# A change to a kernel

A Trainium2 kernel in raw Bass. Each change is traced through the code before it is run; then its result is given, and at the end why.

## The inputs

From the reference program:

~~~python
D_MODEL = 2048
BATCH = 1
SEQ = 512
DEPTH = 1
CHUNK = 64
QBLK = 128
N_MIXERS = 3
EPS = 1e-6
MLA_HEADS = 16
MLA_Q_LORA = 512
MLA_KV_LORA = 512
MLA_NOPE = 128
MLA_ROPE = 64
MLA_V = 128
ROPE_THETA = 10000.0
CONV_WIDTH = 3
SSM_D_INNER = 2 * D_MODEL
SSM_HEAD_DIM = 64
SSM_HEADS = SSM_D_INNER // SSM_HEAD_DIM
SSM_GROUPS = 8
SSM_STATE = 128
SSM_CONV = 4
SSM_CONV_DIM = SSM_D_INNER + 2 * SSM_GROUPS * SSM_STATE
SSM_IN_DIM = 2 * SSM_D_INNER + 2 * SSM_GROUPS * SSM_STATE + SSM_HEADS
MLP_HIDDEN = 4 * D_MODEL
N_MLA_LAYERS = len(range(0, DEPTH, N_MIXERS))
N_CONV_LAYERS = len(range(1, DEPTH, N_MIXERS))
N_SSM_LAYERS = len(range(2, DEPTH, N_MIXERS))
kernel_name = "hybrid_mla_shortconv_ssd_trunk"
~~~

The reference program's inputs, by name, type and shape:

~~~text
x: float32 [1, 512, 2048]
c: float32 [1, 2048]
positions: int32 [1, 512]
ada_w: float32 [1, 2, 2048, 6144]
ada_b: float32 [1, 2, 6144]
norm_pre: float32 [1, 2, 2048]
norm_post: float32 [1, 2, 2048]
mla_w_down: float32 [1, 2048, 1088]
mla_q_norm: float32 [1, 512]
mla_w_uq: float32 [1, 512, 3072]
mla_kv_norm: float32 [1, 512]
mla_w_ukv: float32 [1, 512, 4096]
mla_w_o: float32 [1, 2048, 2048]
conv_w_in: float32 [0, 2048, 6144]
conv_w: float32 [0, 3, 2048]
conv_w_out: float32 [0, 2048, 2048]
ssm_w_in: float32 [0, 2048, 10304]
ssm_conv_w: float32 [0, 4, 6144]
ssm_conv_b: float32 [0, 6144]
ssm_dt_bias: float32 [0, 64]
ssm_a_log: float32 [0, 64]
ssm_d: float32 [0, 64]
ssm_norm: float32 [0, 4096]
ssm_w_out: float32 [0, 4096, 2048]
mlp_up: float32 [1, 2048, 8192]
mlp_down: float32 [1, 8192, 2048]
~~~

## The kernel

This version passes the check below. Parts that the changes do not touch are left out, as marked.

~~~python
from contextlib import ExitStack
import concourse.bass as bass
from concourse import mybir
F32 = mybir.dt.float32
F32R = mybir.dt.float32r
I32 = mybir.dt.int32
ALU = mybir.AluOpType
ACT = mybir.ActivationFunctionType
AX_X = mybir.AxisListType.X
P = 128
D = 2048
KT = D // P
TOK = 512
TT = TOK // P
LORA = 512
LT = LORA // P
HEADS = 16
# ... lines 18 to 23 left out
PAIRS = HEADS // 2
HIDDEN = 4 * D
CH = 512
CHUNKS = HIDDEN // CH
SCALE = float(QD) ** -0.5
# ... lines 29 to 32 left out
UNIT = 2048
# ... lines 34 to 37 left out
U_MLP = 12 + 4 * (PAIRS - 1) + 2
# ... lines 39 to 48 left out
S_QN, S_KN, S_QR, S_V, S_PT, S_AO = (0, 2), (4, 6), (8, 9), (10, 12), (14, 18), (22, 24)
S_AT = [(3, 384), (4, 0), (3, 0), (2, 0)]
P_AT = [0, 128, 384, 768]
ROPE_A, ROPE_B = 1280, 1792
# ... lines 53 to 56 left out
def trunk(nc, x, c, positions, ada_w, ada_b, norm_pre, norm_post, w_down, q_norm, w_uq, kv_norm,
# ... lines 58 to 61 left out
    def sem(name):
        return ctx.enter_context(nc.semaphore(name))
    big = sb("big", [P, 32, 512], F32R)
    y = sb("y", [P, TT, D])
    lat = sb("lat", [P, 2, 8, 512], F32R)
    raw = sb("raw", [P, 2, UNIT])
    split = sb("split", [P, 2, 2, UNIT], F32R)
    ada = sb("ada", [P, 2, UNIT])
    scr = sb("scr", [P, 5 * 512])
    krope = sb("krope", [P, 2, 2, 512], F32R)
# ... lines 72 to 81 left out
    four = sb("four", [P, 4, KT])
    stat = sb("stat", [P, 96])
    ps = ctx.enter_context(nc.psum_tensor("ps", [P, 8, 512], F32))
    x1_dram = nc.dram_tensor("x1_scratch", [TOK, D], F32, kind="Internal").ap()
    row_dram = nc.dram_tensor("row_scratch", [4, D], F32, kind="Internal").ap()
    par_full = sem("par_full")
    x_full = [sem(f"x_full{t}") for t in range(TT)]
    q_full = sem("q_full")
    raw_full = [sem(f"raw_full{s}") for s in range(2)]
    ada_full = [sem(f"ada_full{s}") for s in range(3)]
    consts = sem("consts")
    ones_done = sem("ones_done")
    hi_done, lo_done, unit_used = sem("hi_done"), sem("lo_done"), sem("unit_used")
    ada_step = sem("ada_step")
    col_ps, col_saved = sem("col_ps"), sem("col_saved")
    par_ps, par_cols = sem("par_ps"), sem("par_cols")
    dve_own = sem("dve_own")
    c_exp = sem("c_exp")
    ss_done, var_done, sd_done, xn_done = sem("ss_done"), sem("var_done"), sem("sd_done"), sem("xn_done")
    xt_ps, xt_out = sem("xt_ps"), sem("xt_out")
    mod_done, h_hi, h_lo = sem("mod_done"), sem("h_hi"), sem("h_lo")
    down_ps, lat_out, sq_sum, lat_sum = (sem(n) for n in ("down_ps", "lat_out", "sq_sum", "lat_sum"))
    lat_var, lat_sd, lat_mul, lat_hi, lat_lo = (sem(n) for n in ("lat_var", "lat_sd", "lat_mul", "lat_hi", "lat_lo"))
    ang_done, trig_done = sem("ang_done"), sem("trig_done")
    kr_ps, kr_rot, kr_hi, kr_lo = sem("kr_ps"), sem("kr_rot"), sem("kr_hi"), sem("kr_lo")
    y_zero = sem("y_zero")
    pj_ps, pj_hi, pj_lo, q_rot = sem("pj_ps"), sem("pj_hi"), sem("pj_lo"), sem("q_rot")
    s_ps, s_max, nbias, s_exp, p_norm = (sem(n) for n in ("s_ps", "s_max", "nbias", "s_exp", "p_norm"))
    t_ps, t_hi, t_lo, pv_ps, ao_hi, ao_lo = (sem(n) for n in ("t_ps", "t_hi", "t_lo", "pv_ps", "ao_hi", "ao_lo"))
    wo_ps, wo_added = sem("wo_ps"), sem("wo_added")
    four_done, four_ps, four_out, four_put = (sem(n) for n in ("four_done", "four_ps", "four_out", "four_put"))
# ... lines 113 to 119 stand in the diff
    up_ps, act_relu, act_sq, hid_hi, hid_lo = (sem(n) for n in ("up_ps", "act_relu", "act_sq", "hid_hi", "hid_lo"))
    dn_ps, dn_added = sem("dn_ps"), sem("dn_added")
    blk_sq, blk_gate, last_gate = sem("blk_sq"), sem("blk_gate"), sem("last_gate")
    out_done, out_put = sem("out_done"), sem("out_put")
    x2 = x.rearrange("b s d -> (b s) d")
# ... lines 125 to 128 left out
    def rows(w, r0, n, c0, cols):
        return w[r0:r0 + n * P, c0:c0 + cols].rearrange("(k p) n -> p k n", p=P)
# ... lines 131 to 134 left out
    def product(o, st, mv, first, last):
        nc.tensor.matmul(o, st[0], mv[1], start=first, stop=False)
        nc.tensor.matmul(o, st[0], mv[0], start=False, stop=False)
        return nc.tensor.matmul(o, st[1], mv[0], start=False, stop=last)
    def h_of(k):
# ... lines 140 to 147 stand in the diff
        return [stat[:, 32 + 16 * i + q:33 + 16 * i + q] for i in range(3)]
    def x1_again(t):
        return big[:, 4 * t:4 * t + 4, :].rearrange("p k n -> p (k n)").bitcast(F32)
    def ada_slot(s):
        return ada[:, s, :] if s < 2 else scr[:, 512:512 + UNIT]
# ... lines 153 to 161 left out
    def raw_count(u, slot):
        n = 8 * (u - slot) + 16
        if slot == 0 and not (isinstance(u, int) and u < U_ATT):
            n -= 16 * (PAIRS + 1)
# ... lines 166 to 168 left out
    def lat_square(n):
        return y[:, 2, n * 512:(n + 1) * 512] if n < 4 else ada[:, 1, (n - 4) * 512:(n - 3) * 512]
    def lat_row(i, j):
        return y[:, 3, (2 * i + j) * 512:(2 * i + j + 1) * 512]
    def v_view(i):
        return big[:, S_V[i]:S_V[i] + 2, :].rearrange("p s (t n) -> p (s t) n", t=2)
# ... lines 175 to 177 left out
    def _(sp):
        def unit(u, src_list, slot, full=None):
            if not isinstance(u, int) or u >= 2:
                sp.wait_ge(lo_done, u - 1)
            for dst, src in src_list:
                sp.dma_start(dst, src).then_inc(full or raw_full[slot], 16)
        def ada_unit(m, slot, src, ring=2):
            if not isinstance(m, int):
                sp.wait_ge(ada_step, 4 * (m - 1))
            elif m == 2:
                sp.wait_ge(ang_done, 1)
            elif m >= ring:
                sp.wait_ge(ada_step, 4 * (m + 1 - ring))
            sp.dma_start(ada_slot(slot).rearrange("p (k n) -> p k n", k=4), src).then_inc(ada_full[slot], 16)
        b_rows = ada_b.rearrange("l s (r e) -> (l s r) e", e=P)
        sp.dma_start(scr[0:KT, P:2 * P], c.rearrange("b (r e) -> (b r) e", e=P)).then_inc(par_full, 16)
        sp.dma_start(scr[0:N_B, 0:P], b_rows).then_inc(par_full, 16)
        o = KT
        for a, n in ((norm_pre.rearrange("l s (r e) -> (l s r) e", e=P), 2 * KT),
# ... lines 197 to 199 left out
            sp.dma_start(scr[o:o + n, P:2 * P], a).then_inc(par_full, 16)
            o += n
        sp.dma_start(stat[:, 0:1], inv_freq).then_inc(par_full, 16)
        sp.dma_start(scr[:, 512:1024].bitcast(I32), positions.broadcast_to([P, TOK])).then_inc(par_full, 16)
        for t in range(TT):
            sp.dma_start(y[:, t, :], x2[t * P:(t + 1) * P, :]).then_inc(x_full[t], 16)
# ... lines 206 to 215 left out
        def ada_two(p, a):
            for i in (0, 1):
                if a < 4:
                    src = ada_w[0, 1][(a + i) * 512:(a + i + 1) * 512, bass.ds(p * 512, 512)]
                else:
                    layer, col = p // (PAIRS // 2), 2 * D + (p % (PAIRS // 2)) * 512
                    src = ada_w[0][bass.ds(layer, 1), (a + i - 4) * 512:(a + i - 3) * 512, bass.ds(col, 512)]
                    src = src.rearrange("s r n -> (s r) n")
                if isinstance(p, int) and p == 0 and a + i == 1:
                    sp.wait_ge(lat_lo, 8)
                ada_unit(32 + 8 * p + a + i, i, src.rearrange("(k p) n -> p k n", p=P))
        def pair_units(p, before=None):
            u = u_pair(p)
            first = isinstance(p, int) and p == 0
            q_src = w_q[:, bass.ds(p * (2 * QD), 2 * QD)].rearrange("(k p) n -> p k n", p=P)
            kv_col = 0 if first else (before * 2 + 2) * KVD
            kv_src = w_kv[:, bass.ds(kv_col, 2 * KVD)].rearrange("(k p) n -> p k n", p=P)
            q_dst = raw_of(0, 4, 2 * QD)
# ... lines 234 to 241 left out
            if not first:
# ... lines 243 to 245 left out
            if not first:
# ... lines 247 to 249 left out
            if not first:
# ... lines 251 to 253 left out
        with sp.Fori(0, PAIRS - 1) as before:
            pair_units(before + 1, before)
        last = rows(w_out, (PAIRS - 1) * 256, 2, 0, D)
        cuts = [(k, a, b) for k in (0, 1) for a, b in ((0, 512), (512, 768), (768, 1024))]
        unit(U_MLP - 2, [(raw_of(0, 2, 1024)[:, k, a:b], last[:, k, a:b]) for k, a, b in cuts], 0, q_full)
        ada_two(PAIRS - 1, 6)
        unit(U_MLP - 1, [(raw_of(1, 2, 1024), last[:, :, 1024:])], 1)
        def row(i):
            sp.dma_start(row_at[i], row_dram[i:i + 1, :].broadcast_to([P, D])).then_inc(row_full[i], 16)
        def up_unit(c, kk):
            src = up[kk * 512:(kk + 1) * 512, bass.ds(c * CH, CH)]
            unit(U_MLP + 8 * c + kk, [(raw_of(kk, 4, 512), src.rearrange("(k p) n -> p k n", p=P))], kk % 2)
        def down_unit(c, n):
            src = dn[bass.ds(c * CH, CH), n * 512:(n + 1) * 512]
            unit(U_MLP + 8 * c + 4 + n, [(raw_of(n, 4, 512), src.rearrange("(k p) n -> p k n", p=P))], n % 2)
        up_unit(0, 0)
        sp.wait_ge(four_out, 1)
        sp.dma_start(row_dram.rearrange("s (k e) -> (s k) e", e=P), acc[0:4 * KT, 0, 0:P]).then_inc(four_put, 16)
        sp.dma_start(res_tile(0), x2[0:P, :]).then_inc(res_full[0], 16)
        sp.wait_ge(four_put, 16)
        row(0)
# ... lines 275 to 281 stand in the diff
            if t + 2 < TT:
                sp.dma_start(res_tile(t), x2[(t + 2) * P:(t + 3) * P, :]).then_inc(res_full[t % 2], 16)
            if t == 0:
                up_unit(0, 1)
        row(3)
# ... lines 287 to 290 left out
        with sp.Fori(1, CHUNKS) as c_:
# ... lines 292 to 295 left out
        sp.wait_ge(up_ps, 4 * CHUNKS)
        for t in range(TT):
            sp.wait_ge(x1_put[t], 16)
            sp.dma_start(x1_again(t), x1_dram[t * P:(t + 1) * P, :]).then_inc(x1_full[t], 16)
        for t in range(TT):
            for i, (a, b) in enumerate(((0, D - CH), (D - CH, D))):
                sp.wait_ge(out_done, 2 * t + i + 1)
                sp.dma_start(out2[t * P:(t + 1) * P, a:b], y[:, t, a:b]).then_inc(out_put, 16)
        sp.wait_ge(out_put, 16 * 2 * TT)
    @block.gpsimd
    def _(pool):
        G = nc.gpsimd
# ... lines 308 to 310 left out
        nc.gpsimd.memset(krope[:].bitcast(F32), 0.0).then_inc(consts, 1)
# ... lines 312 to 316 left out
        def lo(u, slot, words=UNIT):
            pool.wait_ge(hi_done, u + 1)
            nc.gpsimd.tensor_tensor(split[:, slot, 1, :words], raw[:, slot, :words],
                                    split[:, slot, 0, :words].bitcast(F32), ALU.subtract).then_inc(lo_done, 1)
        def lo_parts(u, parts):
            pool.wait_ge(hi_done, u + 1)
            for r, s in parts:
                op = nc.gpsimd.tensor_tensor(s[1], r, s[0].bitcast(F32), ALU.subtract)
            op.then_inc(lo_done, 1)
        for kk in range(4):
            lo(U_A[kk], 0)
            lo(U_B[kk], 1, 4 * 384)
            for k in range(4 * kk, 4 * kk + 4):
                pool.wait_ge(h_hi, k + 1)
# ... lines 331 to 348 stand in the diff
            for j in range(4):
# ... lines 350 to 367 stand in the diff
            G.memset(y[:, t, :], 0.0).then_inc(y_zero, 1)
        for j in range(2, 8):
            lo(U_MLP + j, j % 2)
        with pool.Fori(1, CHUNKS) as c_:
            for j in range(8):
                lo(U_MLP + 8 * c_ + j, j % 2)
        pool.wait_ge(row_full[3], 16)
        for t in range(TT):
            pool.wait_ge(dn_added, 16 * (CHUNKS - 1) + 12 + t + 1)
            G.tensor_tensor(scr[:, t * 512:(t + 1) * 512], y[:, t, D - 512:D], row_at[3][:, D - 512:D],
                            ALU.mult).then_inc(last_gate, 1)
    @block.scalar
    def _(act):
        def unit_hi(u, slot, used=None, count=None, parts=None, full=None, words=UNIT):
            act.wait_ge(*(full or (raw_full[slot], raw_count(u, slot))))
            if used is not None:
                act.wait_ge(used, count)
            for r, s in parts or [(raw[:, slot, :words], [split[:, slot, 0, :words]])]:
                op = nc.scalar.activation(s[0], r, ACT.Copy)
            op.then_inc(hi_done, 1)
        act.wait_ge(par_cols, 1)
        nc.scalar.activation(csil[:, 1, :], pcol[:, C_C:C_C + KT], ACT.Exp, scale=-1.0).then_inc(c_exp, 1)
        def row_root(stage, t):
            total, root, _ = stat_cols(stage, t)
            q = STATS.index((stage, t))
            squares = krope[:].rearrange("p a b n -> p (a b n)")
            nc.scalar.activation(squares, y[:, t, :], ACT.Square, accum_out=total).then_inc(ss_done, 1)
            act.wait_ge(ss_done, TT + q + 1)
            nc.scalar.activation(root, total, ACT.Sqrt, bias=eps_col, scale=1.0 / D).then_inc(sd_done, 1)
        for t in range(TT):
            act.wait_ge(x_full[t], 16)
            squares = big[:, 4 * t:4 * t + 4, :].rearrange("p s n -> p (s n)")
# ... lines 400 to 402 left out
        for k in range(KT):
            act.wait_ge(xt_ps, k + 1)
            nc.scalar.activation(xt_view[:, k], ps[:, k % 4, :].rearrange("p (t c) -> p t c", t=TT),
                                 ACT.Copy).then_inc(xt_out, 1)
# ... lines 407 to 409 left out
        for kk in range(4):
            for u in (U_A[kk], U_B[kk]):
                words = 4 * 512 if u % 2 == 0 else 4 * 384
                if u < 2:
                    unit_hi(u, u % 2, words=words)
                else:
                    unit_hi(u, u % 2, unit_used, u - 1, words=words)
            for k in range(4 * kk, 4 * kk + 4):
                act.wait_ge(mod_done, k + 1)
                nc.scalar.activation(big[:, k, :].rearrange("p (t c) -> p t c", t=TT), xt_view[:, k],
                                     ACT.Copy).then_inc(h_hi, 1)
        def latent_out(n, b):
            act.wait_ge(down_ps, n + 1)
            nc.scalar.activation(lat_tile(n), ps[:, b, :], ACT.Copy)
            nc.scalar.activation(lat_square(n), ps[:, b, :], ACT.Square).then_inc(lat_out, 1)
        def latent_root(i):
            act.wait_ge(lat_var, i + 1)
            nc.scalar.activation(lat_row(i, 0), lat_row(i, 0), ACT.Sqrt).then_inc(lat_sd, 1)
        def latent_hi(i):
            for n in range(4 * i, 4 * i + 4):
                act.wait_ge(lat_mul, n + 1)
                nc.scalar.activation(lat[:, 0, n, :], lat_square(n), ACT.Copy).then_inc(lat_hi, 1)
        for n in range(4):
            latent_out(n, n)
        unit_hi(U_C[0], 0, down_ps, 4, c_parts(0))
        for n in range(4, 7):
            latent_out(n, n)
        unit_hi(U_C[1], 1, down_ps, 7, c_parts(1))
        latent_root(0)
        unit_hi(10, 0, unit_used, 7, full=(q_full, 16 * Q_PARTS))
        latent_hi(0)
        latent_out(7, 0)
        latent_root(1)
        act.wait_ge(kr_rot, 1)
# ... lines 444 to 451 stand in the diff
        def pair(p):
            first = isinstance(p, int) and p == 0
            u = u_pair(p)
# ... lines 455 to 464 stand in the diff
                unit_hi(u + 2, 0, pj_ps, 7 * p + 3, full=(raw_full[0], 16 * (5 + p)))
            def exps(hd):
                n = 2 * p + hd
                act.wait_ge(nbias, n + 1)
                if not (first and hd == 0):
                    act.wait_ge(t_ps, n)
                for i in range(TT):
                    b, o = S_AT[i]
                    ln = (i + 1) * P
                    op = nc.scalar.activation(scr[:, P_AT[i]:P_AT[i] + ln], ps[:, b, o:o + ln], ACT.Exp,
                                              bias=stat[:, 12 + i:13 + i], scale=SCALE,
                                              accum_out=stat[:, 16 + i:17 + i])
                op.then_inc(s_exp, 1)
            def turned_hi(hd):
                n = 2 * p + hd
                act.wait_ge(t_ps, n + 1)
                if not (first and hd == 0):
                    act.wait_ge(pv_ps, n)
                for i in T_ORDER:
                    dst = big[:, S_PT[0]:S_PT[0] + i + 1, i * P:(i + 1) * P]
                    b, o = t_at(i, hd)
                    src = ps[:, b, o:o + (i + 1) * P].rearrange("p (j c) -> p j c", c=P)
                    nc.scalar.activation(dst, src, ACT.Copy).then_inc(t_hi, 1)
            exps(0)
            proj_hi(5, v_view(0)[:, 0:2], ps[:, 5, :].rearrange("p (t n) -> p t n", t=2))
            proj_hi(6, v_view(0)[:, 2:4], ps[:, 6, :].rearrange("p (t n) -> p t n", t=2))
            if not first:
                unit_hi(u + 3, 1, pj_ps, 7 * p + 7)
            turned_hi(0)
            exps(1)
            if first:
                unit_hi(12, 0, pj_ps, 3, full=(q_full, 16 * Q_PARTS * 2))
            else:
                unit_hi(u + 4, 0, wo_ps, 16 * (p - 1) + 8, full=(q_full, 16 * Q_PARTS * (p + 2)))
            turned_hi(1)
            act.wait_ge(pv_ps, 2 * p + 2)
            for hd in (0, 1):
                nc.scalar.activation(big[:, S_AO[0] + hd, :], ps[:, (7, 4)[hd], :], ACT.Copy).then_inc(ao_hi, 1)
            if first:
                unit_hi(13, 1, pj_ps, 7)
            else:
                unit_hi(u + 5, 1, wo_ps, 16 * p)
        pair(0)
        with act.Fori(1, PAIRS) as p:
            pair(p)
# ... lines 510 to 517 stand in the diff
            else:
                act.wait_ge(res_added[t], 1)
            row_root(stage, t)
# ... lines 521 to 529 stand in the diff
            m = 4 * n + t
            act.wait_ge(dn_added, 16 * (CHUNKS - 1) + m + 1)
            if m >= 4:
                act.wait_ge(blk_sq, m - 3)
            nc.scalar.activation(krope[:, t // 2, t % 2, :], y[:, t, n * 512:(n + 1) * 512], ACT.Square,
                                 accum_out=stat[:, 80 + 4 * t + n:81 + 4 * t + n]).then_inc(blk_sq, 1)
        def mlp(c_, last=False):
            u = U_MLP + 8 * c_
            for j in range(2, 5):
                unit_hi(u + j, j % 2, unit_used, 7 + 3 * c_ + j - 1)
            for j in range(4):
# ... lines 541 to 544 left out
                nc.scalar.activation(scr[:, (j % 2) * 512:(j % 2 + 1) * 512], ps[:, j, :],
                                     ACT.Relu).then_inc(act_relu, 1)
                act.wait_ge(act_relu, n + 1)
                nc.scalar.activation(lat[:, 0, j, :], scr[:, (j % 2) * 512:(j % 2 + 1) * 512],
                                     ACT.Square).then_inc(hid_hi, 1)
            unit_hi(u + 5, 1, up_ps, 4 * c_ + 4)
            for n in range(4):
                if n in (1, 2):
                    unit_hi(u + 5 + n, (5 + n) % 2, dn_ps, 16 * c_ + 4 * n)
                for t in range(TT) if last else ():
                    block_square(n, t)
                    if n == 3:
                        total, root, _ = stat_cols(3, t)
                        act.wait_ge(ss_done, TT + 8 + t + 1)
                        nc.scalar.activation(root, total, ACT.Sqrt, bias=eps_col, scale=1.0 / D).then_inc(sd_done, 1)
        mlp(0)
        def next_up(c_):
            for j in (0, 1):
                unit_hi(U_MLP + 8 * c_ + j, j, dn_ps, 16 * (c_ - 1) + 12 + 4 * j)
# ... lines 564 to 569 left out
    def _(dve):
        own = [0]
        def link(op):
            own[0] += 1
            op.then_inc(dve_own, 1)
            dve.wait_ge(dve_own, own[0])
        V = nc.vector
# ... lines 577 to 602 left out
        V.tensor_scalar(stat[:, 8:12], stat[:, 4:8], 1.0 / D, EPS, ALU.mult, ALU.add).then_inc(var_done, 1)
# ... lines 604 to 607 left out
        def ada_steps(chunk0, s0, s1):
            for s in range(s0, s1):
                k, row, which = s % 4, s % 16, s // 16
                if isinstance(chunk0, int) and chunk0 < 8:
                    m = 4 * chunk0 + s // 4
                    slot, full = m % 3, m // 3 + 1
                else:
                    slot, full = (s // 4) % 2, 2 * chunk0 - 16 + 11 + s // 8 + 1
                cols = ada_slot(slot)[:, k * 512:(k + 1) * 512]
                if k == 0:
                    dve.wait_ge(ada_full[slot], 16 * full)
                if row == 0:
                    if not (isinstance(chunk0, int) and chunk0 == 0):
                        dve.wait_ge(col_ps, chunk0 + which - 1)
                    op = V.tensor_scalar(acc[:, which, :], cols, csil[:, 0, 0:1], None, ALU.mult)
                else:
                    dve.wait_ge(ada_step, 16 * chunk0 + s)
                    op = V.scalar_tensor_tensor(out=acc[:, which, :], in0=cols, scalar=csil[:, 0, row:row + 1],
                                                in1=acc[:, which, :], op0=ALU.mult, op1=ALU.add)
                op.then_inc(ada_step, 1)
        for kk in range(4):
            cols = slice(4 * kk, 4 * kk + 4)
            ada_steps(2 * kk, 0, 32)
            dve.wait_ge(col_ps, 2 * kk + 2)
            V.tensor_tensor(mod[:, 0, cols], ps[:, 7, 0:4], pcol[:, C_B + 4 * kk:C_B + 4 * kk + 4], ALU.add)
            link(V.tensor_tensor(mod[:, 1, cols], ps[:, 7, 4:8],
                                 pcol[:, C_B + KT + 4 * kk:C_B + KT + 4 * kk + 4], ALU.add))
            V.scalar_tensor_tensor(out=mod[:, 1, cols], in0=mod[:, 1, cols], scalar=1.0,
                                   in1=pcol[:, C_PRE + 4 * kk:C_PRE + 4 * kk + 4], op0=ALU.add,
                                   op1=ALU.mult).then_inc(col_saved, 2)
            dve.wait_ge(col_saved, 2 * kk + 2)
            for k in range(4 * kk, 4 * kk + 4):
                dve.wait_ge(xt_out, k + 1)
                V.tensor_scalar(xt_view[:, k], xt_view[:, k], mod[:, 1, k:k + 1], mod[:, 0, k:k + 1],
                                ALU.mult, ALU.add).then_inc(mod_done, 1)
        def latent_square_sum(i):
            first = lat_square(4 * i)
            for n in range(4 * i + 1, 4 * i + 4):
                dve.wait_ge(lat_out, n + 1)
                op = V.tensor_tensor(first, first, lat_square(n), ALU.add)
                if n == 4 * i + 3:
                    op.then_inc(sq_sum, 1)
                else:
                    link(op)
        def latent(i, gcol):
            dve.wait_ge(lat_sum, i + 1)
            V.tensor_scalar(lat_row(i, 0), ps[:, 7, :], 1.0 / LORA, EPS, ALU.mult, ALU.add).then_inc(lat_var, 1)
            dve.wait_ge(lat_sd, i + 1)
            link(V.reciprocal(lat_row(i, 1), lat_row(i, 0)))
            for n in range(4 * i, 4 * i + 4):
# ... lines 658 to 665 stand in the diff
        latent_square_sum(0)
        latent(0, C_QN)
# ... lines 668 to 685 stand in the diff
            V.tensor_copy(sums[:, 1, bass.ds(col, 4)], ps[:, 5, 0:4]).then_inc(col_saved, 1)
        def pair(p):
            first = isinstance(p, int) and p == 0
            m0 = 8 + 2 * p
# ... lines 690 to 711 stand in the diff
                dve.wait_ge(s_ps, 2 * p + hd + 1)
                for i in range(TT):
                    b, o = S_AT[i]
                    op = V.reduce_max(stat[:, 8 + i:9 + i], ps[:, b, o:o + (i + 1) * P], AX_X)
                mine(op, 2 + 2 * hd)
                V.tensor_scalar(stat[:, 12:16], stat[:, 8:12], -SCALE, None, ALU.mult).then_inc(nbias, 1)
            def normed(hd):
                dve.wait_ge(s_exp, 2 * p + hd + 1)
                mine(V.reciprocal(stat[:, 20:24], stat[:, 16:20]), 3 + 2 * hd)
                for i in range(TT):
                    pr = scr[:, P_AT[i]:P_AT[i] + (i + 1) * P]
                    op = V.tensor_scalar(pr, pr, stat[:, 20 + i:21 + i], None, ALU.mult)
                op.then_inc(p_norm, 1)
            def turned_lo(hd):
                for n, i in enumerate(T_ORDER):
                    dve.wait_ge(t_hi, 8 * p + 4 * hd + max(n + 1, 2))
                    dst, hi = (big[:, s:s + i + 1, i * P:(i + 1) * P] for s in (S_PT[1], S_PT[0]))
                    b, o = t_at(i, hd)
                    src = ps[:, b, o:o + (i + 1) * P].rearrange("p (j c) -> p j c", c=P)
                    op = V.tensor_tensor(dst, src, hi.bitcast(F32), ALU.subtract)
                op.then_inc(t_lo, 1)
            def drains(n, steps):
                for t in range(TT):
# ... lines 735 to 747 stand in the diff
            maxima(1)
            drains(1, 16)
            normed(1)
            dve.wait_ge(col_ps, 8 + 2 * p + 1)
            V.tensor_copy(sums[:, 0, bass.ds(4 * p, 4)], ps[:, 5, 0:4]).then_inc(col_saved, 1)
# ... lines 753 to 755 left out
            ada_steps(m0, 28, 29)
            for hd in (0, 1):
                dve.wait_ge(ao_hi, 2 * p + hd + 1)
                V.tensor_tensor(big[:, S_AO[1] + hd, :], ps[:, (7, 4)[hd], :], big[:, S_AO[0] + hd, :].bitcast(F32),
                                ALU.subtract).then_inc(ao_lo, 1)
            ada_steps(m0, 29, 32)
        def wo_add(q, m, order=None):
            n, t = divmod(m, TT)
            b = m % 2 if order is None else order % 4
            order = m if order is None else order
            dst = y[:, t, n * 512:(n + 1) * 512]
            dve.wait_ge(wo_ps, 16 * q + order + 1)
            V.tensor_tensor(dst, dst, ps[:, b, :], ALU.add).then_inc(wo_added, 1)
        pair(0)
        dve.wait_ge(y_zero, TT)
        with dve.Fori(1, PAIRS) as p:
            pair(p)
        own[0] += 5 * PAIRS
        def wo_adds(a, b):
            for order in range(a, b):
                t, n = LAST_WO[order]
                wo_add(PAIRS - 1, 4 * n + t, order)
        wo_adds(0, 2)
        gate_sums(4 * PAIRS - 4, 8 + 2 * PAIRS)
        dve.wait_ge(col_saved, 8 + 2 * PAIRS)
        link(V.tensor_tensor(four[:, 2, :], sums[:, 0, 0:KT], pcol[:, C_B + 48:C_B + 48 + KT], ALU.add))
        link(V.tensor_tensor(four[:, 1, :], sums[:, 0, KT:], pcol[:, C_B + 64:C_B + 64 + KT], ALU.add))
        link(V.scalar_tensor_tensor(out=four[:, 1, :], in0=four[:, 1, :], scalar=1.0,
                                    in1=pcol[:, C_PRE + KT:C_PRE + 2 * KT], op0=ALU.add, op1=ALU.mult))
        for s in (0, 1):
            b0 = C_B + 48 * s + 32
            link(V.tensor_tensor(four[:, 3 * s, :], sums[:, 1, s * KT:(s + 1) * KT], pcol[:, b0:b0 + KT], ALU.add))
            op = V.tensor_tensor(four[:, 3 * s, :], four[:, 3 * s, :],
# ... lines 789 to 793 left out
        def rstd(stage, t):
            _, root, one = stat_cols(stage, t)
            dve.wait_ge(sd_done, 2 + STATS.index((stage, t)))
            link(V.reciprocal(one, root))
            return one
        def residual(t):
            one = rstd(1, t)
# ... lines 801 to 807 stand in the diff
        def gained(t):
            one = rstd(2, t)
            dve.wait_ge(row_full[1], 16)
            dve.wait_ge(x1_put[t], 16)
            V.scalar_tensor_tensor(out=y[:, t, :], in0=y[:, t, :], scalar=one, in1=row_at[1],
                                   op0=ALU.mult, op1=ALU.mult).then_inc(h_mul, 1)
# ... lines 814 to 839 stand in the diff
        def block(m):
            n, t = divmod(m, TT)
            return y[:, t, n * 512:(n + 1) * 512]
        def gated(m):
            n = m // TT
            dve.wait_ge(blk_sq, m + 1)
            V.tensor_tensor(block(m), block(m), row_at[3][:, n * 512:(n + 1) * 512], ALU.mult).then_inc(blk_gate, 1)
        def out_tile(t, part):
# ... lines 848 to 855 left out
            else:
                dve.wait_ge(last_gate, t + 1)
                z, a, b = scr[:, t * 512:(t + 1) * 512], D - 512, D
            V.scalar_tensor_tensor(out=y[:, t, a:b], in0=z, scalar=one, in1=x1_again(t)[:, a:b],
                                   op0=ALU.mult, op1=ALU.add).then_inc(out_done, 1)
        def mlp(c_, last=False):
            for j in range(4):
                n = 4 * c_ + j
                r = scr[:, (j % 2) * 512:(j % 2 + 1) * 512]
                s = scr[:, (2 + j % 2) * 512:(3 + j % 2) * 512]
# ... lines 866 to 869 left out
                V.tensor_tensor(lat[:, 1, j, :], s, lat[:, 0, j, :].bitcast(F32),
                                ALU.subtract).then_inc(hid_lo, 1)
            if last:
                dve.wait_ge(row_full[3], 16)
            for m in range(16):
                t = m % TT
                dve.wait_ge(dn_ps, 16 * c_ + m + 1)
                V.tensor_tensor(block(m), block(m), ps[:, 4 + t, :], ALU.add).then_inc(dn_added, 1)
# ... lines 878 to 891 left out
    def _(pe):
# ... lines 893 to 896 left out
        nc.tensor.transpose(ps[:, 7, N_B:N_PC], scr[0:n2, P:2 * P], ident[0:n2, 0:n2]).then_inc(par_ps, 1)
# ... lines 898 to 912 left out
        for kk in range(4):
# ... lines 914 to 919 left out
            for u, tiles in ((U_A[kk], range(0, 4)), (U_B[kk], range(4, 7))):
                pe.wait_ge(lo_done, u + 1)
                w = halves(u % 2, 4, 512 if tiles[0] == 0 else 384)
                for k in range(4):
                    if tiles[0] == 0:
                        pe.wait_ge(h_lo, 4 * kk + k + 1)
# ... lines 926 to 936 left out
        def latent_sum(i):
            pe.wait_ge(sq_sum, i + 1)
            nc.tensor.matmul(ps[:, 7, :], ones[:], lat_square(4 * i), start=True, stop=True).then_inc(lat_sum, 1)
# ... lines 940 to 957 left out
        def wo_tile(q, m, w, at=None):
# ... lines 959 to 962 left out
            elif at:
                pe.wait_ge(pj_lo, 7 * PAIRS)
                pe.wait_ge(s_exp, 2 * PAIRS)
# ... lines 966 to 968 left out
            for k in (0, 1):
                st = [big[:, S_AO[i] + k, t * P:(t + 1) * P] for i in (0, 1)]
                mv = [v[:, k, (n % 2) * 512:(n % 2 + 1) * 512] for v in w]
                op = product(ps[:, m % banks, :], st, mv, k == 0, k == 1)
            op.then_inc(wo_ps, 1)
        def pair(p):
            first = isinstance(p, int) and p == 0
# ... lines 976 to 978 left out
            def proj(k, b, w_cols, w, base):
                for kt in range(4):
                    op = product(ps[:, b, :], [w_cols(v[:, kt, :]) for v in w],
                                 (lat[:, 0, base + kt, :], lat[:, 1, base + kt, :]), kt == 0, kt == 3)
# ... lines 983 to 985 left out
            if first:
                pe.wait_ge(lat_lo, 4)
# ... lines 988 to 991 left out
            if first:
# ... lines 993 to 996 left out
            proj(1, 0, lambda v: v[:, P:2 * P], wq, 0)
            if not first:
                col_sum(7 + 2 * p, 1, 5, 0)
            proj(2, 1, lambda v: v[:, 2 * P:3 * P], wq, 0)
            pe.wait_ge(lo_done, u + 2)
            pe.wait_ge(pj_lo, 7 * p + 2)
            if first:
                pe.wait_ge(lat_lo, 8)
            proj(3, 0, lambda v: v[:, 0:NOPE], wkv, 4)
            pe.wait_ge(pj_lo, 7 * p + 3)
            proj(4, 1, lambda v: v[:, KVD:KVD + NOPE], wkv, 4)
            def scores(hd):
                pe.wait_ge(pj_lo, 7 * p + 4 + hd)
                if first and hd == 0:
                    pe.wait_ge(kr_lo, 1)
                if hd == 1:
                    pe.wait_ge(s_exp, 2 * p + 1)
                elif not first:
                    pe.wait_ge(s_exp, 2 * p)
                    pe.wait_ge(ao_lo, 2 * p)
                for i in range(TT):
# ... lines 1018 to 1020 left out
                    st = [big[:, s + hd, q] for s in S_QN]
                    mv = [big[:, s + hd, 0:ln] for s in S_KN]
                    product(ps[:, b, o:o + ln], st, mv, True, False)
                    nc.tensor.matmul(ps[:, b, o + i * P:o + ln], mask_u[:], mask_v[:], start=False, stop=False)
                    op = product(ps[:, b, o:o + ln], [big[:, s, q] for s in S_QR],
                                 [krope[:, hd, s, 0:ln] for s in (0, 1)], False, True)
                op.then_inc(s_ps, 1)
            def values():
                for t in range(TT):
                    b, o = 5 + t // 2, (t % 2) * 256
                    if t == 0 and first:
# ... lines 1032 to 1035 left out
                    for kt in range(4):
                        st = [lat[:, i, 4 + kt, t * P:(t + 1) * P] for i in (0, 1)]
# ... lines 1038 to 1041 left out
            def turn(hd):
# ... lines 1043 to 1046 left out
                else:
                    pe.wait_ge(pj_lo, 7 * p + 7)
                    if not first:
                        pe.wait_ge(ao_lo, 2 * p)
                for i in T_ORDER:
                    b, o = t_at(i, hd)
                    for j in range(i + 1):
                        src = scr[:, P_AT[i] + j * P:P_AT[i] + (j + 1) * P]
                        op = nc.tensor.transpose(ps[:, b, o + j * P:o + (j + 1) * P], src, ident[:])
                op.then_inc(t_ps, 1)
            def weighted(hd):
# ... lines 1058 to 1060 left out
                for j in range(TT):
                    st = [v_view(i)[:, j, hd * VDIM:(hd + 1) * VDIM] for i in (0, 1)]
                    mv = [big[:, S_PT[i] + j, j * P:TOK] for i in (0, 1)]
# ... lines 1064 to 1071 left out
            if not first:
# ... lines 1073 to 1077 left out
            if not first:
# ... lines 1079 to 1081 left out
            if not first:
# ... lines 1083 to 1085 left out
            if not first:
# ... lines 1087 to 1089 left out
        with pe.Fori(1, PAIRS) as p:
            pair(p)
        pe.wait_ge(lo_done, U_MLP - 1)
        pe.wait_ge(ao_lo, 2 * PAIRS)
        w_two = [halves(s, 2, 1024) for s in (0, 1)]
        for order, (t, n) in enumerate(LAST_WO):
            if order == 4:
                pe.wait_ge(lo_done, U_MLP)
            wo_tile(PAIRS - 1, order, w_two[n // 2], (n, t))
            if order == 1:
                col_sum(7 + 2 * PAIRS, 1, 5, 0)
            if order == 3:
                pe.wait_ge(four_done, 1)
# ... lines 1103 to 1109 stand in the diff
                pe.wait_ge(ao_lo, 2 * PAIRS)
                pe.wait_ge(four_out, 1)
            for g in range(4):
                for k in range(4 * g, 4 * g + 4):
                    op = nc.tensor.transpose(ps[:, 4 + g, (k % 4) * P:(k % 4 + 1) * P],
                                             y[:, t, k * P:(k + 1) * P], ident[:])
                op.then_inc(xt_ps, 1)
# ... lines 1117 to 1128 left out
        def mlp(c_):
            first = isinstance(c_, int)
            u = U_MLP + 8 * c_
            for kk in range(4):
                if kk == 0 and not first:
                    pe.wait_ge(act_sq, 4 * c_)
                    pe.wait_ge(hid_hi, 4 * c_)
                if first and kk < 2:
# ... lines 1137 to 1139 left out
            for n in range(4):
# ... lines 1141 to 1144 left out
                for k, t in order:
                    if n == 0 and t == 0:
                        pe.wait_ge(hid_lo, 4 * c_ + k + 1)
                    if k == 0 and not (first and n == 0):
                        pe.wait_ge(dn_added, 16 * c_ + 4 * n - 4 + t + 1)
                    st = [lat[:, i, k, t * P:(t + 1) * P] for i in (0, 1)]
                    op = product(ps[:, 4 + t, :], st, [v[:, k, :] for v in w], k == 0, k == 3)
                    if k == 3:
# ... lines 1153 to 1164 stand in the diff
            mlp(c_)
    ctx.close()
_INS = ["x", "c", "positions", "ada_w", "ada_b", "norm_pre", "norm_post", "mla_w_down", "mla_q_norm",
        "mla_w_uq", "mla_kv_norm", "mla_w_ukv", "mla_w_o", "mlp_up", "mlp_down"]
def kernel(**inputs):
# ... lines 1170 to 1185 left out
~~~

## The check

Each version is built for the chip and then run in the instruction-level simulator with its race detector on. The run must end, and the outputs must be finite and agree with the reference within bounds. A version can fail by a data race, a semaphore race, a deadlock, NaN or inf, wrong values, a read of memory that it has not written, or a refusal by the build. The simulator fills memory that was never written with NaN and refuses most reads of bytes that still belong to an earlier tile. The race detector takes semaphore waits and drains, with what follows from them, as order. Queue order serves between TensorE's matmuls and transposes, except in the row-tile case below; on another engine it does not order a compute instruction's write after an earlier compute instruction's read, whatever the distance. It also counts as data races, when nothing orders them, two engines on one PSUM bank and 32-partition quadrant, reads included; two matmuls from different row tiles of one tiling mode into one bank and quadrant; and two Pool instructions in which different Q7 cores both read or both write the same 16 partitions, the cores being counted from each operand's start partition. A wait on an engine's compute instruction covers its earlier compute instructions. Most reads of SBUF or PSUM bytes last written under another tensor's name are refused, padding included.

## Change 1, to the kernel above

~~~diff
--- before.py
+++ after.py
@@ -113,7 +113,6 @@
     row_full = [sem(f"row_full{i}") for i in range(4)]
     res_full = [sem(f"res_full{s}") for s in range(2)]
     res_mul, h_mul = sem("res_mul"), sem("h_mul")
-    h_add = [sem(f"h_add{t}") for t in range(TT)]
     res_added = [sem(f"res_added{t}") for t in range(TT)]
     x1_put = [sem(f"x1_put{t}") for t in range(TT)]
     x1_full = [sem(f"x1_full{t}") for t in range(TT)]
@@ -140,8 +139,7 @@
         return big[:, k, :], big[:, 16 + k, :]
     def res_tile(t):
         return ada[:, 1, :] if t % 2 == 0 else scr[:, 0:D]
-    lat_rows = [lat[:, 0, 4 * i:4 * i + 4, :].rearrange("p k n -> p (k n)").bitcast(F32) for i in (0, 1)]
-    row_at = [ada[:, 0, :], lat_rows[0], lat_rows[1], ada[:, 0, :]]
+    row_at = {0: ada[:, 0, :], 1: lat[:, 0, 0:4, :].rearrange("p k n -> p (k n)").bitcast(F32), 3: ada[:, 0, :]}
     STATS = [(1, 0), (1, 1), (1, 2), (2, 0), (1, 3), (2, 1), (2, 2), (2, 3)] + [(3, t) for t in range(TT)]
     def stat_cols(stage, t):
         q = STATS.index((stage, t))
@@ -275,7 +273,6 @@
         sp.wait_ge(t_ps, 2 * PAIRS)
         sp.dma_start(res_tile(1), x2[P:2 * P, :]).then_inc(res_full[1], 16)
         row(1)
-        row(2)
         for t in range(TT):
             sp.wait_ge(res_added[t], 1)
             sp.dma_start(x1_dram[t * P:(t + 1) * P, :], y[:, t, :]).then_inc(x1_put[t], 16)
@@ -331,18 +328,16 @@
                 G.tensor_tensor(big[:, 16 + k, :].rearrange("p (t c) -> p t c", t=TT), xt_view[:, k],
                                 big[:, k, :].bitcast(F32).rearrange("p (t c) -> p t c", t=TT),
                                 ALU.subtract).then_inc(h_lo, 1)
-        def latent_lo(i):
-            for n in range(4 * i, 4 * i + 4):
-                pool.wait_ge(lat_hi, n + 1)
-                G.tensor_tensor(lat[:, 1, n, :], lat_square(n), lat[:, 0, n, :].bitcast(F32),
-                                ALU.subtract).then_inc(lat_lo, 1)
         for u in (8, 9):
             lo_parts(u, c_parts(u % 2))
         lo(10, 0)
-        latent_lo(0)
+        for n in range(4):
+            pool.wait_ge(lat_hi, n + 1)
+            G.tensor_tensor(lat[:, 1, n, :], lat_square(n), lat[:, 0, n, :].bitcast(F32),
+                            ALU.subtract).then_inc(lat_lo, 1)
         lo(11, 1)
-        latent_lo(1)
         pool.wait_ge(lat_lo, 8)
+        pool.wait_ge(kr_lo, 1)
         for t in range(TT):
             G.memset(y[:, t, :], 0.0).then_inc(y_zero, 1)
         with pool.Fori(1, PAIRS) as p:
@@ -350,18 +345,11 @@
                 lo(u_pair(p) + j, j % 2)
         for j in (0, 1):
             lo(U_MLP - 2 + j, j)
-        def add_shift(t):
-            pool.wait_ge(row_full[2], 16)
-            pool.wait_ge(h_mul, t + 1)
-            G.tensor_tensor(y[:, t, :], y[:, t, :], row_at[2], ALU.add).then_inc(h_add[t], 1)
-        for t in (0, 1):
+        for t in (0, 1, 2):
             pool.wait_ge(res_mul, t + 1)
-            pool.wait_ge(res_full[t], 16)
+            pool.wait_ge(res_full[t % 2], 16 * (t // 2 + 1))
             G.tensor_tensor(y[:, t, :], y[:, t, :], res_tile(t), ALU.add).then_inc(res_added[t], 1)
-        add_shift(0)
-        add_shift(1)
         lo(U_MLP, 0)
-        add_shift(2)
         lo(U_MLP + 1, 1)
         for t in range(TT):
             pool.wait_ge(xt_ps, KT + 4 * (t + 1))
@@ -444,8 +432,7 @@
         for par in (0, 1):
             for half in (0, 1):
                 r0 = 64 * half + 32 * par
-                op = nc.scalar.activation(krope[r0:r0 + 32, par, 0, :], scr[r0:r0 + 32, ROPE_A:ROPE_A + 512],
-                                          ACT.Copy)
+                op = nc.scalar.activation(krope[r0:r0 + 32, par, 0, :], lat_row(0, 0)[r0:r0 + 32], ACT.Copy)
         op.then_inc(kr_hi, 1)
         unit_hi(11, 1, kr_ps, 1)
         latent_hi(1)
@@ -455,10 +442,12 @@
             def proj_hi(k, dst, src):
                 act.wait_ge(pj_ps, 7 * p + k + 1)
                 nc.scalar.activation(dst, src, ACT.Copy).then_inc(pj_hi, 1)
-            act.wait_ge(q_rot, p + 1)
-            proj_hi(0, big[:, S_QR[0], :], scr[:, ROPE_A:ROPE_A + 512])
-            proj_hi(1, big[:, S_QN[0], :], ps[:, 0, :])
-            proj_hi(2, big[:, S_QN[0] + 1, :], ps[:, 1, :])
+            for k in (1, 2, 0) if first else (0, 1, 2):
+                if k == 0:
+                    act.wait_ge(q_rot, p + 1)
+                    proj_hi(0, big[:, S_QR[0], :], scr[:, ROPE_A:ROPE_A + 512])
+                else:
+                    proj_hi(k, big[:, S_QN[0] + k - 1, :], ps[:, k - 1, :])
             proj_hi(3, big[:, S_KN[0], :], ps[:, 0, :])
             proj_hi(4, big[:, S_KN[0] + 1, :], ps[:, 1, :])
             if not first:
@@ -510,8 +499,11 @@
         def turned_h(t):
             for g in range(4):
                 act.wait_ge(xt_ps, KT + 4 * t + g + 1)
-                nc.scalar.activation(big[:, 4 * g:4 * g + 4, t * P:(t + 1) * P],
-                                     ps[:, 4 + g, :].rearrange("p (k c) -> p k c", c=P), ACT.Copy).then_inc(h_hi, 1)
+                for j in range(4):
+                    k = 4 * g + j
+                    op = nc.scalar.activation(big[:, k, t * P:(t + 1) * P], ps[:, 4 + g, j * P:(j + 1) * P],
+                                              ACT.Identity, bias=four[:, 2, k:k + 1])
+                op.then_inc(h_hi, 1)
         for stage, t in STATS[:8]:
             if stage == 1:
                 act.wait_ge(wo_added, 16 * (PAIRS - 1) + LAST_WO.index((t, 3)) + 1)
@@ -521,9 +513,8 @@
             if (stage, t) == (2, 1):
                 unit_hi(U_MLP, 0, wo_ps, 16 * PAIRS)
                 turned_h(0)
-            if (stage, t) == (2, 2):
-                unit_hi(U_MLP + 1, 1, wo_ps, 16 * PAIRS)
-                turned_h(1)
+        unit_hi(U_MLP + 1, 1, wo_ps, 16 * PAIRS)
+        turned_h(1)
         turned_h(2)
         turned_h(3)
         def block_square(n, t):
@@ -658,8 +649,7 @@
                 g = gcol + n - 4 * i
                 V.scalar_tensor_tensor(out=lat_square(n), in0=lat_tile(n), scalar=pcol[:, g:g + 1],
                                        in1=lat_row(i, 1), op0=ALU.mult, op1=ALU.mult).then_inc(lat_mul, 1)
-        def rotate(b):
-            A, B = scr[:, ROPE_A:ROPE_A + 512], scr[:, ROPE_B:ROPE_B + 512]
+        def rotate(b, A=scr[:, ROPE_A:ROPE_A + 512], B=scr[:, ROPE_B:ROPE_B + 512]):
             V.tensor_tensor(A, ps[:, b, :], trig[:, 0, :], ALU.mult)
             V.tensor_tensor(B[0:64], ps[64:128, b, :], trig[0:64, 1, :], ALU.mult)
             return V.tensor_tensor(B[64:128], ps[0:64, b, :], trig[64:128, 1, :], ALU.mult)
@@ -668,18 +658,22 @@
         latent_square_sum(1)
         dve.wait_ge(kr_ps, 1)
         dve.wait_ge(trig_done, 2)
-        link(rotate(3))
-        V.tensor_tensor(scr[:, ROPE_A:ROPE_A + 512], scr[:, ROPE_A:ROPE_A + 512], scr[:, ROPE_B:ROPE_B + 512],
-                        ALU.add).then_inc(kr_rot, 1)
+        key = lat_row(0, 0)
+        link(rotate(3, key, lat_row(0, 1)))
+        V.tensor_tensor(key, key, lat_row(0, 1), ALU.add).then_inc(kr_rot, 1)
         latent(1, C_KVN)
-        dve.wait_ge(kr_hi, 1)
-        for par in (0, 1):
-            for half in (0, 1):
-                r0 = 64 * half + 32 * par
-                op = V.tensor_tensor(krope[r0:r0 + 32, par, 1, :], scr[r0:r0 + 32, ROPE_A:ROPE_A + 512],
-                                     krope[r0:r0 + 32, par, 0, :].bitcast(F32), ALU.subtract)
-        op.then_inc(kr_lo, 1)
-        dve.wait_ge(kr_lo, 1)
+        for n in range(4, 8):
+            dve.wait_ge(lat_hi, n + 1)
+            V.tensor_tensor(lat[:, 1, n, :], lat_square(n), lat[:, 0, n, :].bitcast(F32),
+                            ALU.subtract).then_inc(lat_lo, 1)
+        def key_lo():
+            dve.wait_ge(kr_hi, 1)
+            for par in (0, 1):
+                for half in (0, 1):
+                    r0 = 64 * half + 32 * par
+                    op = V.tensor_tensor(krope[r0:r0 + 32, par, 1, :], key[r0:r0 + 32],
+                                         krope[r0:r0 + 32, par, 0, :].bitcast(F32), ALU.subtract)
+            op.then_inc(kr_lo, 1)
         own_base = own[0]
         def gate_sums(col, count):
             dve.wait_ge(col_ps, count)
@@ -690,22 +684,26 @@
             def mine(op, k):
                 op.then_inc(dve_own, 1)
                 dve.wait_ge(dve_own, own_base + 5 * p + k)
-            def proj_lo(k, dst, src, hi):
-                dve.wait_ge(pj_hi, 7 * p + k + 1)
+            def proj_lo(k, dst, src, hi, number=None):
+                dve.wait_ge(pj_hi, 7 * p + (k if number is None else number) + 1)
                 V.tensor_tensor(dst, src, hi.bitcast(F32), ALU.subtract).then_inc(pj_lo, 1)
+            if first:
+                proj_lo(1, big[:, S_QN[1], :], ps[:, 0, :], big[:, S_QN[0], :], 0)
+                proj_lo(2, big[:, S_QN[1] + 1, :], ps[:, 1, :], big[:, S_QN[0] + 1, :], 1)
             dve.wait_ge(pj_ps, 7 * p + 1)
             mine(rotate(2), 1)
             V.tensor_tensor(scr[:, ROPE_A:ROPE_A + 512], scr[:, ROPE_A:ROPE_A + 512],
                             scr[:, ROPE_B:ROPE_B + 512], ALU.add).then_inc(q_rot, 1)
             if not first:
                 ada_steps(m0, 0, 1)
-            proj_lo(0, big[:, S_QR[1], :], scr[:, ROPE_A:ROPE_A + 512], big[:, S_QR[0], :])
-            proj_lo(1, big[:, S_QN[1], :], ps[:, 0, :], big[:, S_QN[0], :])
-            if not first:
+            proj_lo(0, big[:, S_QR[1], :], scr[:, ROPE_A:ROPE_A + 512], big[:, S_QR[0], :], 2 if first else 0)
+            if first:
+                key_lo()
+            else:
+                proj_lo(1, big[:, S_QN[1], :], ps[:, 0, :], big[:, S_QN[0], :])
                 gate_sums(4 * p - 4, 8 + 2 * p)
-            if not first:
                 ada_steps(m0, 1, 4)
-            proj_lo(2, big[:, S_QN[1] + 1, :], ps[:, 1, :], big[:, S_QN[0] + 1, :])
+                proj_lo(2, big[:, S_QN[1] + 1, :], ps[:, 1, :], big[:, S_QN[0] + 1, :])
             proj_lo(3, big[:, S_KN[1], :], ps[:, 0, :], big[:, S_KN[0], :])
             proj_lo(4, big[:, S_KN[1] + 1, :], ps[:, 1, :], big[:, S_KN[0] + 1, :])
             def maxima(hd):
@@ -735,13 +733,15 @@
                     if not first:
                         wo_add(p - 1, 4 * n + t)
                     ada_steps(m0, steps + t, steps + t + 1)
-            ada_steps(m0, 0 if first else 4, 6)
+            ada_steps(m0, *((0, 4) if first else (4, 6)))
             maxima(0)
-            ada_steps(m0, 6, 10)
+            ada_steps(m0, *((4, 8) if first else (6, 10)))
             normed(0)
             for k, s in ((5, 0), (6, 2)):
                 proj_lo(k, v_view(1)[:, s:s + 2], ps[:, k, :].rearrange("p (t n) -> p t n", t=2),
                         v_view(0)[:, s:s + 2])
+            if first:
+                ada_steps(m0, 8, 10)
             drains(0, 10)
             turned_lo(0)
             ada_steps(m0, 14, 16)
@@ -801,7 +801,7 @@
             dve.wait_ge(row_full[0], 16)
             V.scalar_tensor_tensor(out=y[:, t, :], in0=y[:, t, :], scalar=one, in1=row_at[0],
                                    op0=ALU.mult, op1=ALU.mult).then_inc(res_mul, 1)
-            if t >= 2:
+            if t == 3:
                 dve.wait_ge(res_mul, t + 1)
                 dve.wait_ge(res_full[t % 2], 16 * (t // 2 + 1))
                 V.tensor_tensor(y[:, t, :], y[:, t, :], res_tile(t), ALU.add).then_inc(res_added[t], 1)
@@ -814,26 +814,26 @@
         def turned_lo(t):
             for g in range(4):
                 dve.wait_ge(h_hi, KT + 4 * t + g + 1)
-                V.tensor_tensor(big[:, 16 + 4 * g:20 + 4 * g, t * P:(t + 1) * P],
-                                ps[:, 4 + g, :].rearrange("p (k c) -> p k c", c=P),
-                                big[:, 4 * g:4 * g + 4, t * P:(t + 1) * P].bitcast(F32),
-                                ALU.subtract).then_inc(h_lo, 1)
+                for j in range(4):
+                    k = 4 * g + j
+                    op = V.scalar_tensor_tensor(out=big[:, 16 + k, t * P:(t + 1) * P],
+                                                in0=ps[:, 4 + g, j * P:(j + 1) * P], scalar=four[:, 2, k:k + 1],
+                                                in1=big[:, k, t * P:(t + 1) * P].bitcast(F32),
+                                                op0=ALU.add, op1=ALU.subtract)
+                op.then_inc(h_lo, 1)
         wo_adds(4, 8)
         residual(0)
         wo_adds(8, 12)
         residual(1)
         wo_adds(12, 16)
+        gained(0)
         residual(2)
-        gained(0)
+        residual(3)
         gained(1)
-        residual(3)
         turned_lo(0)
         gained(2)
         turned_lo(1)
         gained(3)
-        dve.wait_ge(h_mul, TT)
-        dve.wait_ge(row_full[2], 16)
-        V.tensor_tensor(y[:, 3, :], y[:, 3, :], row_at[2], ALU.add).then_inc(h_add[3], 1)
         turned_lo(2)
         turned_lo(3)
         dve.wait_ge(y_zero, 2 * TT)
@@ -1103,7 +1103,7 @@
                 nc.tensor.transpose(ps[0:4 * KT, 5, 0:P], four[:].rearrange("p s k -> p (s k)"),
                                     ident[:]).then_inc(four_ps, 1)
         def turn_h(t):
-            pe.wait_ge(h_add[t], 1)
+            pe.wait_ge(h_mul, t + 1)
             if t:
                 pe.wait_ge(h_lo, KT + 4 * t)
             else:
@@ -1153,12 +1153,12 @@
                         op.then_inc(dn_ps, 1)
         turn_h(0)
         turn_h(1)
+        turn_h(2)
         pe.wait_ge(wo_added, 16 * PAIRS)
         pe.wait_ge(h_lo, KT + 4 * 2)
         up_part(U_MLP, 0, 0, TOK // 2)
-        turn_h(2)
+        turn_h(3)
         up_part(U_MLP, 1, 0, TOK // 2)
-        turn_h(3)
         pe.wait_ge(h_lo, KT + 4 * TT)
         mlp(0)
         with pe.Fori(1, CHUNKS) as c_:
~~~

### Trace

1. The diff, hunk by hunk.
- The `h_add` semaphores go.
- `row_at` loses row 2 and becomes a dict.
- SP no longer issues `row(2)`.
- Pool: `latent_lo(1)` goes, and `pool.wait_ge(kr_lo, 1)` is added before the `y` memset. `add_shift` goes, and Pool adds residuals for t = 0, 1, 2.
- ACT: the key's hi copies read `lat_row(0, 0)`. Pair 0 runs `proj_hi` in order 1, 2, 0.
- ACT: `turned_h` becomes four Identity activations per bank, with bias `four[:, 2, k]`. `turned_h(1)` moves after the STATS loop.
- DVE: `rotate` takes A and B, and the key uses `y[:, 3, 0:1024]`. DVE makes `lat_lo` for n = 4..7. `key_lo` moves into pair 0, `proj_lo` gets a number, and the `ada_steps` ranges shift.
- DVE: `residual` adds only t = 3, `turned_lo` adds the shift, and the order of `gained` and `residual` changes.
- PE: `turn_h` waits on `h_mul`, and `turn_h(2)` and `turn_h(3)` move earlier.

2. Row removal. Row 2 fed only `add_shift` and the `h_add[3]` add. The shift now comes from `four[:, 2, k:k+1]`, written by `V.tensor_tensor(four[:, 2, :], ...)` through `link`. After the transpose, partition e of block k is feature 128k+e, so a per-partition bias is the right form. ACT reaches it through `xt_ps`, which follows PE's `h_mul` wait on DVE, itself after that link. `row_at` is indexed only with 0, 1 and 3 in the printed lines.

3. New operands. `activation` takes a [128, 1] bias and reads PSUM, and the Trainium skill allows both. The DVE `scalar_tensor_tensor` has one PSUM tensor, one SBUF tensor and an SBUF scalar, all starting at partition 0, so it is legal. hi is (ps + shift) rounded, and lo is (ps + shift) - hi, as the pair needs. `op.then_inc(h_hi, 1)` sits on the fourth piece and covers the earlier three.

4. Key buffers. Does `rotate(3, key, lat_row(0, 1))` overwrite `lat_row(0, 1)` while `latent(0)`'s four products still read it? Both are DVE, where queue order does not serve. Between them, `latent_square_sum(1)` contains `link(op)` for n = 5 and 6, whose wait covers the earlier products. `lat_row(0, 0)` was last read by the linked reciprocal. The rotation's own writes are linked before the add.

5. Does the Pool memset of `y` hit the key or the latent squares? The key's last reader is `key_lo`, which ends in `kr_lo`, and Pool waits for that. ACT's key reads precede `kr_hi`, which `key_lo` awaits. `lat_row(1, 1)` is read by the `lat_mul` products before the `lat_lo` ops that Pool's wait of 8 covers. Ordered.

6. Does that Pool wait deadlock? `key_lo` needs `proj_lo(0)`, hence `pj_hi` 3, hence `q_rot`, hence PE's first projections. These need `lo(10)` and the latents of n < 4, which Pool issued earlier, and `lo(11)` also precedes the wait. No cycle in the printed lines.

7. Pair 0 order. ACT increments `pj_hi` for k = 1, 2, 0, and DVE waits 1, 2, 3 with numbers 0, 1, 2. PE's `pj_lo` wait of 2 before `proj(3)` on bank 0 now counts k = 1 and 2, so bank 0 is free. The wait of 3 before `proj(4)` on bank 1 is met later still. Scores wait for `pj_lo` 4, past `proj_lo(0)`. `ada_steps` in pair 0 runs 0-4, 4-8, 8-10, then `drains(0, 10)`, with no step lost.

8. `lat_lo` now has two producers. Before, Pool alone incremented it, in order n = 0..7. Now Pool does `.then_inc(lat_lo, 1)` for n = 0..3, and DVE does the same for n = 4..7. The unchanged consumer is
`if first:` / `pe.wait_ge(lat_lo, 4)`,
which is meant to cover `lat[:, 1, 0:4]`. Can DVE's increments help meet it?

9. DVE's n = 4 waits for `lat_hi` 5, given by ACT's `latent_hi(1)`. That follows `latent_hi(0)`, `latent_out(7, 0)`, `latent_root(1)`, the key copies and `unit_hi(11, 1, kr_ps, 1)`. Does anything there wait for Pool's n = 0..3?
- `unit_hi(11)` waits for the raw load of unit 11. SP's `unit` waits `lo_done` 10, i.e. Pool's units 0..9, before `lo(10)` and therefore before Pool's first `lat_lo`.
- `kr_ps` comes from PE's work on units 8 and 9.
- `lat_mul`, `lat_sum`, `lat_var` and `lat_sd` run among DVE, PE and ACT.
- SP's `lat_lo` 8 wait guards an ada load. It cannot stand before unit 11's load, because n = 4..7 need `unit_hi(11)` first.

SP's load block is left out, but the printed dependencies give no edge from Pool's `lat_lo` to DVE's.

10. Nor does DVE wait for PE to pass the wait of 4. Its inputs, `lat_sum` 2 and `kr_ps`, precede pair 0 on PE, and ACT's `latent_hi(1)` precedes `act` pair 0. By hand: if Pool is slow on `lo(10)` and n = 0, 1, DVE may finish n = 4, 5 first. Then `lat_lo` is 4 with n = 2, 3 unwritten, and PE multiplies stale `lat[:, 1, 2:4]`. Even if the simulated timing has Pool first, the increments are unordered and different sets can meet the wait. A PE wait on `lo_done` 11 would not help, since Pool's latents come after `lo(10)`.

11. The other `lat_lo` waits ask for 8, the total, so every increment is needed. Only the wait of 4 is ambiguous. The residual adds avoid this, because `res_added[t]` is one semaphore per t although Pool and DVE share the work.

12. Tail. `gained(0)` before `residual(2)` needs `sd_done` 5, i.e. the roots through (2, 0). ACT reaches that after (1, 2), whose `wo_added` count comes from `wo_adds(8, 12)`, before `residual(1)`. `residual(3)` needs `res_full[1]` at 32, loaded after `res_added[1]`, which Pool gives. `turn_h(2)` waits `h_lo` KT+8 from `turned_lo(1)`, issued before `gained(3)`; `turn_h(3)` waits KT+12. No cycle.

13. Weighing. Layout, values and tail hold. The fault is `lat_lo`, incremented by two unordered engines under a partial wait of 4. It is a semaphore race first; any stale read of `lat[:, 1]` follows from it. It is met early in pair 0. The forecast is a semaphore race, with a data race as the nearest alternative.

Verdict before the run: it fails with a semaphore race (chance of passing: 8 in 100).

### Result

The version failed with a semaphore race.

~~~text
SemaphoreRace: DVE (I-1845) increments semaphore 140:lat_lo from 4 to 5 and is not ordered after PE (I-3359)'s wait for it >= 4, which can be met by Pool (I-566) (incremented it to 1), Pool (I-568) (incremented it to 2), Pool (I-570) (incremented it to 3), Pool (I-572) (incremented it to 4) and also by Pool (I-566) (incremented it to 1), Pool (I-568) (incremented it to 2), Pool (I-570) (incremented it to 3) and this update: on hardware the wait may pass after either.
~~~

## Trying a fix

Step 10 found it: PE's `lat_lo` wait for 4 means Pool's four increments (I-566 to I-572), but DVE's 4-to-5 increment (I-1845) is unordered with both wait and increments. DVE must first wait for Pool's four; this leaves the totals of 8 unchanged.

~~~diff
--- before.py
+++ after.py
@@ -663,4 +663,5 @@
         V.tensor_tensor(key, key, lat_row(0, 1), ALU.add).then_inc(kr_rot, 1)
         latent(1, C_KVN)
+        dve.wait_ge(lat_lo, 4)
         for n in range(4, 8):
             dve.wait_ge(lat_hi, n + 1)
~~~

DVE's increments now follow all four that PE's wait counts, so none can stand in for one. The new wait itself can be met only by Pool. Pool's first four products need `lo(10)` and `latent_hi(0)`, neither of which waits for DVE's later products, so no cycle appears. All waits for 8 still need both engines. The main risk is a second fault in pair 0 or the tail, hidden by this early failure. Chance of passing: 84 in 100.

The patched version passed the check.

The run confirms that the race is gone and that no second fault showed in the simulator; the patched version was not run on a chip. The patch cures the fault, with more order than the data need: DVE's four subtracts now stand behind Pool's four. That gives up their possible overlap. DVE still makes its half, so the change is kept. The wait was one choice and not a must: a semaphore of DVE's own for n = 4 to 7, waited for beside `lat_lo` wherever all eight are needed, would also keep DVE out of PE's wait for 4.

## Why change 1 failed

The rule: an increment that a wait did not count is safe when it is ordered after the wait or after the increments counted. The patch supplies the second. Before the change Pool alone raised `lat_lo`, in the order of n, which protected the wait.

A chip could be harmed: the Trainium skill's "Trainium Architecture — The Big Picture" has engines run in parallel, synchronized only through semaphores, so PE may multiply `lat[:, 1, 3]` before Pool writes it.

The trace in hindsight. The forecast before the first run was right. Steps 8 to 10 decided it and hold. Step 10's example, "DVE may finish n = 4, 5 first" with Pool's n = 2 and 3 unwritten, is one possible mix; three increments from Pool and one from DVE would meet the wait as well.

Step 9 leaned on left-out lines for SP's loads, and said so. The failing run settles that no hidden edge supplied the missing order. The patched version's pass settles, for the simulator only, the doubts of steps 5, 6 and 12: neither the memset of `y` nor the reordered tail raced or deadlocked.

To carry over. When part of a loop's work moves to another engine but keeps its semaphore, list every wait on that semaphore below the full total and ask which mixes of increments can meet it; give each engine its own semaphore unless every increment that such a wait does not count is ordered after the wait or after the increments that it counts.
